# A change to a kernel

A Trainium2 kernel in raw Bass. Each change is traced through the code before it is run; then its result is given, and at the end why.

## The inputs

From the reference program:

~~~python
D_MODEL = 1024
BATCH = 1
SEQ = 1024
DEPTH = 2
N_A_LAYERS = DEPTH // 2
N_B_LAYERS = DEPTH - N_A_LAYERS
SSM_WIDTH = D_MODEL
GROUP = 16
N_GROUPS = SSM_WIDTH // GROUP
STATE = 64
DT_MIN = 1e-3
DT_MAX = 1e-1
N_HEADS = 16
HEAD_DIM = D_MODEL // N_HEADS
ATTN_WIDTH = N_HEADS * HEAD_DIM
Q_BLOCK = 128
EPS = 1e-6
GRID_W = 64
CTX_LEN = 256
NORM_EPS = 1e-6
ROPE_BASE = 10000.0
NEG_INF = -1e30
A_HEADS = 8
A_KV_HEADS = 2
A_HEAD_DIM = 64
WINDOW = 128
A_BLOCK = 128
B_WIDTH = 512
B_GROUPS = 4
B_CHUNK = 128
C_HEADS = 8
C_Q_LORA = 384
C_KV_LORA = 256
C_NOPE = 64
C_ROPE = 32
C_V = 64
C_BLOCK = 128
D_WIDTH = 512
D_CONV = 3
N_EXPERTS = 16
EXPERT_FF = 1024
EC_FACTOR = 2
A_Q_W = A_HEADS * A_HEAD_DIM
A_KV_W = A_KV_HEADS * A_HEAD_DIM
EVEN_CTX_COLS = 2 * A_KV_W
EVEN_IN = EVEN_CTX_COLS + A_Q_W + 2 * B_WIDTH
EVEN_OUT = A_Q_W + B_WIDTH
ODD_CTX_COLS = C_KV_LORA + C_ROPE
ODD_IN = ODD_CTX_COLS + C_Q_LORA + 3 * D_WIDTH
ODD_OUT = C_HEADS * C_V + D_WIDTH
N_ODD = DEPTH // 2
def setup_inputs(seed=0):
    out = dict(first_inputs(seed))
    for name, value in second_inputs(seed + 1).items():
        if name != "x":
            out[name + "_2"] = value
    return out
def setup_inputs(seed=0):
    import zlib
    import numpy as np
    out = dict(_drawn_inputs(seed))
    spreads = {}
    factors = {'a_norm_g': 8.0,
     'a_mod_b': 6.313,
     'a_A_re': 8.0,
     'a_b_glu': 8.0,
     'kv_norm_g': 8.0,
     'kv_mod_b': 8.0,
     'k_norm_g': 8.0,
     'b_norm_g': 8.0,
     'b_mod_b': 5.692,
     'q_norm_g': 8.0,
     'ctx_2': 3.312,
     'mod_b_2': 3.663,
     'norm2_g_2': 3.68,
     'ev_sink_2': 64.0,
     'ev_sgu_norm_g_2': 22.418,
     'ev_sgu_b_2': 11.843,
     'od_q_norm_g_2': 8.0,
     'od_w_uq_2': 3.658,
     'od_kv_norm_g_2': 8.0,
     'od_conv_w_2': 3.23}
    for name, (base, spread) in spreads.items():
        noise = np.random.default_rng([zlib.crc32(name.encode()), seed]).standard_normal(out[name].shape)
        drawn = base * np.exp(spread * noise) if base else spread * noise
        out[name] = jnp.asarray(drawn.astype(out[name].dtype))
    for name, factor in factors.items():
        out[name] = (out[name] * factor).astype(out[name].dtype)
    return out
~~~

## The kernel

This version passes the check below. Parts that the changes do not touch are left out, as marked.

~~~python
import math
import numpy as np
import concourse.bass as bass
from concourse import mybir
from contextlib import ExitStack
F32 = mybir.dt.float32
U32 = mybir.dt.uint32
I32 = mybir.dt.int32
ACT = mybir.ActivationFunctionType
ALU = mybir.AluOpType
AXX = mybir.AxisListType.X
P = 128
D = 1024
SEQ = 1024
KT = D // P
NT = SEQ // P
CTX = 256
NTC = NT + CTX // P
NTOK = SEQ + CTX
EPS = 1e-6
NEG = -1e30
GROUPS, STATE, GRP = 64, 64, 16
T_CH = 8
NCH = SEQ // T_CH
NPAIR = GROUPS // 2
SEG_L = 8
N_SEG = NCH // SEG_L
HD = 64
HB = 16
HW_ = 8
HC = 8
QKC = 96
NE = 16
CAP = 2 * SEQ // NE
CAPC = 2 * CTX // NE
# ... lines 36 to 57 left out
MC_A, MC_KV, MC_B, MC_L = 0, 24, 40, 64
V_C, V_LAT, V_CTX = 0, 1, 2
C_ID, C_ONE, C_TRI, C_CAUSAL, C_PREV = range(5)
GS_A, GS_KV, GS_B, GS_1L0, GS_1C0, GS_2L0, GS_2C0, GS_1L1, GS_1C1, GS_2L1 = range(10)
class Link:
    def __init__(self, eng, sem):
        self.eng, self.sem, self.n = eng, sem, 0
# ... lines 65 to 68 left out
class Core:
    def __init__(self, nc, ctx, io):
        self.nc, self.io = nc, io
        def sb(name, shape, dt=F32):
            return ctx.enter_context(nc.sbuf_tensor(name, shape, dt))
        self.ring = sb("w_ring", [P, RING, TILE])
        self.arena = sb("arena", [P, 38400])
        self.consts = sb("consts", [P, 5, P])
        self.modcol = sb("modcol", [P, 160, 3])
        self.gs = sb("gs", [P, 10, KT])
        self.gains = sb("gains", [P, 7, KT])
        self.cols = sb("cols", [P, 40])
        self.small = sb("small", [P, 900])
        self.psum = ctx.enter_context(nc.psum_tensor("psum", [P, 8, 512], F32))
        self.bank = [self.psum[:, i, :] for i in range(8)]
        self.loaded = [ctx.enter_context(nc.semaphore(f"w_loaded{i}")) for i in range(RING)]
        self.ctx = ctx
        self.scratch = {}
        self.of_block = []
# ... lines 88 to 93 left out
    def at(self, off, *shape):
        n = int(np.prod(shape))
        assert off + n <= 38400, (off, shape)
        v = self.arena[:, off:off + n]
        if len(shape) == 1:
            return v
        names = [f"a{i}" for i in range(len(shape))]
        return v.rearrange(f"p ({' '.join(names)}) -> p {' '.join(names)}",
                           **{a: s for a, s in zip(names[1:], shape[1:])})
    def const(self, i):
        return self.consts[:, i, :]
    def sems(self, prefix, names):
        new = [self.nc.alloc_semaphore(f"{prefix}_{n}") for n in names.split()]
        self.of_block += new
        return new
# ... lines 109 to 120 left out
    def shift(self, col, variant):
        return lambda k: self.modcol[:, col + k, variant:variant + 1]
    def gain(self, g):
        return lambda k: self.gs[:, g, k:k + 1]
A_V, A_S, A_U, A_Y, A_M = 0, 9216, 17472, 26624, 34816
# ... lines 126 to 138 left out
        last = cr.nc.tensor.matmul(bank[g:g + 32, :], cs[:, 4 * k:4 * k + 32], w[:, k, :],
                                   start=(k < 4), stop=(k >= 4))
# ... lines 141 to 143 left out
        last = cr.nc.tensor.matmul(dst[:, 3 * j:3 * j + 3], mrow[:, j * P:(j + 1) * P], sel[:, 0:3], start=True, stop=True)
# ... lines 145 to 150 left out
    for g, gain, col, var in gains:
        ln(nc.vector.scalar_tensor_tensor(cr.gs[:, g, :], cr.modcol[:, col:col + 8, var], 1.0, cr.gains[:, gain, :], ALU.add, ALU.mult))
def block_mods_and_tables(cr):
    nc, io = cr.nc, cr.io
    s_c, s_row, s_tr, s_used, s_sel, s_dve, s_in, s_e, s_ed, s_v, s_bd, s_g, s_kmm, s_kst, s_kd0, s_kd1, s_gt, s_gte, s_zd = cr.sems(
        "mod", "c_loaded row_copied transposed tile_used selector dve in_loaded act dve_for_act v_done bd_done g_done k_mm k_staged k_stored0 k_stored1 g_transposed g_copied zeros_stored")
# ... lines 157 to 165 left out
    c_r, c_i, b_r, b_i, bb_r, bb_i = [tabs[:, i] for i in range(6)]
# ... lines 167 to 177 left out
    half = NPAIR // 2
    K_AT = 8
    with nc.Block() as block:
# ... lines 181 to 266 left out
        def _(dve):
# ... lines 268 to 307 left out
            bc = lambda v: v.unsqueeze(2).broadcast_to([P, NPAIR, GRP])
# ... lines 309 to 342 left out
            i16 = b_i[0:two, 0].unsqueeze(1).broadcast_to([two, NPAIR, GRP])
            d16 = dcol[0:two, :].unsqueeze(2).broadcast_to([two, NPAIR, GRP])
            tt(Dd[0:two], i16, d16, ALU.mult).then_inc(s_bd, 1)
# ... lines 346 to 372 left out
                    if t % 2:
                        k_evict(4 * m + t // 2)
# ... lines 375 to 389 stand in the diff
        if to is None:
            self.free(act, n)
            to = self.xn[n % 2]
        elif n:
            act.wait_ge(self.ss, n)
        self.cr.nc.scalar.activation(to, self.src(self.tiles[n]), ACT.Square, accum_out=self.stat[:, 0, n:n + 1]).then_inc(self.ss, 1)
    def free(self, act, n):
        if n >= 2:
            act.wait_ge(self.tr, 2 * (n - 1))
            if self.store:
                act.wait_ge(self.st[n % 2], 16 * (n // 2))
    def normed(self, act, n):
        nc = self.cr.nc
        act.wait_ge(self.var, n + 1)
        nc.scalar.activation(self.stat[:, 2, n:n + 1], self.stat[:, 1, n:n + 1], ACT.Sqrt).then_inc(self.std, 1)
        act.wait_ge(self.rst, n + 1)
# ... lines 406 to 432 stand in the diff
                                                   self.xn[n % 2][:, k * P:(k + 1) * P], self.cr.const(C_ID))
            last.then_inc(self.tr, 1)
    def keep(self, eng):
        for n, i in enumerate(self.tiles):
            eng.wait_ge(self.xnr, n + 1)
# ... lines 438 to 443 stand in the diff
        self.full, self.empty = cr.sems(prefix, "product_ready product_taken")
        self.cr, self.n = cr, 0
# ... lines 446 to 459 left out
        last = cr.nc.tensor.matmul(bank_ap, l, r, start=(k == 0), stop=(k == len(pairs) - 1))
    last.then_inc(un.full, 1)
    un.n += 1
def block_a_in(cr):
    nc, io = cr.nc, cr.io
    uT, zT = cr.dram("u_T", [D, SEQ]), cr.dram("z_T", [D, SEQ])
    st0, st1, u_in = cr.sems("ain", "stored0 stored1 u_loaded")
    x_in = cr.sems("ain", "x_loaded0 x_loaded1 x_loaded2 x_loaded3")
    st = (st0, st1)
    hT = cr.at(A_U, KT, SEQ)
    xa = cr.at(A_S, NT, D)
# ... lines 471 to 477 stand in the diff
    with nc.Block() as block:
        @block.sync
        def _(sp):
            for q in range(4):
                sp.dma_start(xa[:, 2 * q:2 * q + 2], io["x"].rearrange("b (c t) d -> (b c) t d", t=T_CH)[:, 2 * q:2 * q + 2]).then_inc(x_in[q], 16)
# ... lines 483 to 506 left out
        def _(pool):
            for u in range(NU):
                m, h = 4 * (u // 8) + u % 4, u // 4 % 2
                dst = (uT if m < KT else zT)[(m % KT) * P:(m % KT + 1) * P, h * 512:(h + 1) * 512]
                pool.wait_ge(un.empty, u + 1)
                pool.dma_start(dst, stage[:, u % 2]).then_inc(st[u % 2], 16)
            for s in range(2):
# ... lines 514 to 523 stand in the diff
            for i in range(4):
                fol.pe(pe, i)
            for t in range(4):
                cr.wait_w(pe, W_AIN + t)
# ... lines 528 to 534 stand in the diff
                        if t == 0 and h == 0:
                            fol.pe(pe, 4 + m)
def block_ssm(cr):
    nc = cr.nc
    Kd = cr.dram("k_lags", [GRP, GROUPS, 2 * P])
    m0, m1, b_full, b_empty, s_link, s_scan, y_full, y_empty, v_used, v_row, v_tr = cr.sems(
# ... lines 541 to 543 left out
    S = cr.at(A_SS, 2, NPAIR, SCOL)
# ... lines 545 to 548 left out
    sm = cr.small
# ... lines 550 to 556 left out
    with nc.Block() as block:
# ... lines 558 to 634 left out
        def _(dve):
# ... lines 636 to 658 left out
            half = NPAIR // 2
# ... lines 660 to 682 left out
def gate_diag(cr, diag, col, variant, sem):
    for k in range(KT):
        last = cr.nc.vector.tensor_scalar(diag[:, k * P:(k + 1) * P], cr.const(C_ID), cr.shift(col, variant)(k), None, ALU.mult)
    last.then_inc(sem, 1)
def gate_rows(cr, diag, banks, sem):
    for k in range(KT):
        last = cr.nc.tensor.matmul(cr.bank[banks[k // 4]][:, (k % 4) * P:(k % 4 + 1) * P], cr.const(C_ONE),
                                   diag[:, k * P:(k + 1) * P], start=True, stop=True)
    last.then_inc(sem, 1)
def X(cr):
    return cr.at(0, NTC, D)
def block_a_out(cr):
    nc, io = cr.nc, cr.io
    zT = cr.dram("z_T", [D, SEQ])
    x_in, z0, z1, t_full, t_empty, sg, s_l, s_g, d_ok, g_mm, g_ok = cr.sems(
# ... lines 698 to 702 left out
    Y = cr.at(A_Y, T_CH, D)
    zs = cr.at(34816, 2, SEQ)
    gate = cr.at(36864, D)
    diag = cr.at(8192, D)
    tmp = cr.at(37888, 512)
    un = Units(cr, "aout")
# ... lines 709 to 715 stand in the diff
        @block.sync
        def _(sp):
            sp.dma_start(Xr[:, 0:NT], io["x"].rearrange("b (i p) d -> (b p) i d", p=P)).then_inc(x_in, 16)
# ... lines 719 to 729 left out
        def _(pe):
            pe.wait_ge(d_ok, 1)
# ... lines 732 to 757 left out
        def _(act):
            act.wait_ge(g_mm, 1)
            for b in range(2):
                nc.scalar.activation(gate[:, b * 512:(b + 1) * 512], cr.bank[6 + b][:, :], ACT.Copy).then_inc(g_ok, 1)
            for u in range(16):
                m, h = u // 2, u % 2
                act.wait_ge(un.full, u + 1)
# ... lines 765 to 771 stand in the diff
            gate_diag(cr, diag, MC_A + 16, V_C, d_ok)
            for v in range(16):
# ... lines 774 to 788 left out
            dve.wait_ge(g_ok, 2)
            for i in range(NT):
                for t in range(2):
                    residual_add(cr, dve, ln, un, 16 + 2 * i + t, tmp, gate[:, t * 512:(t + 1) * 512], Xr[:, i, t * 512:(t + 1) * 512],
# ... lines 793 to 799 stand in the diff
    cr.nc.vector.tensor_tensor(tmp, un.bank(u), gate, ALU.mult).then_inc(un.empty, 1)
    dve.wait_ge(un.empty, u + 1)
    last = cr.nc.vector.tensor_tensor(x, x, tmp, ALU.add)
    if fin is None:
        ln(last)
    else:
        last.then_inc(fin, 1)
def block_heads(cr, name, w0, h_at, head_col, scale, dst_T, dst_rows, rows_func, forget, z_T=False, ahead=None):
    nc, io = cr.nc, cr.io
    hT_d, rows_d = cr.dram(dst_T, [D, SEQ]), cr.dram(dst_rows, [D, SEQ] if z_T else [SEQ, D])
    sq, red, var, std, rst, scaled, turned, placed, link = cr.sems(
        name, "squared reduced variance std rstd scaled turned placed dve")
    st, kst_ = cr.sems(name, "stored0 stored1"), cr.sems(name, "t_stored0 t_stored1")
    nxt, = cr.sems(name, "next_loaded")
    raw = cr.at(18432, NT, D)
    hT = cr.at(h_at, KT, SEQ)
# ... lines 816 to 820 left out
    if forget:
        f_in, f_mm, f_x, f_e, f_l, f_ls, f_cum, f_row, f_st = cr.sems(
# ... lines 823 to 828 left out
    with nc.Block() as block:
        @block.sync
        def _(sp):
            if forget:
                sp.dma_start(fw, io["f_w"]).then_inc(f_in, 16)
                sp.dma_start(fb, io["f_b"].broadcast_to([P, HB])).then_inc(f_in, 16)
# ... lines 835 to 982 left out
    def __init__(self, a, b, keys, terms):
        self.a, self.b, self.keys, self.terms = a, b, keys, terms
class Step:
    def __init__(self, pair, q, pieces, pv, o):
        self.pair, self.q, self.pieces, self.pv, self.o = pair, q, pieces, pv, o
        self.groups = [list(range(n, min(n + 4, len(pv)))) for n in range(0, len(pv), 4)]
        self.width = pieces[-1].b
A_OT = 10240
def attention(cr, name, steps, loads, pre, late, s_buf, t_buf, r_buf, sink=None, gate=None, own=None, prep=None):
    nc = cr.nc
    qk, mx, pr, tra, trb, tea, teb, inv, pv, rc, ev, link, lt, own_ok, gated = cr.sems(
        name, "scores maxima probs turned0 turned1 placed0 placed1 inverses products scales outputs dve late_loaded own_masks gated")
    ld = cr.sems(name, "loaded0 loaded1")
    tr, te = (tra, trb), (tea, teb)
# ... lines 997 to 1005 left out
    sm = cr.small
# ... lines 1007 to 1010 left out
    on_act = lambda s, h: h == 0 or s % 2 == 1
# ... lines 1012 to 1018 left out
    def place(eng, copy, s, g, h):
        G = goff[s] + g
        n = len(steps[s].groups[g])
        eng.wait_ge(tr[h], G + 1)
        copy(t_buf[:, h, G % 2, 0:n * P], cr.bank[4 + h][:, 0:n * P]).then_inc(te[h], 1)
# ... lines 1024 to 1233 left out
A_H = 20480
def block_out(cr, name, w0, nt, gates, tiles, col, router=None, homes=(A_OT, A_H)):
    nc, io = cr.nc, cr.io
    d_ok, g_mm, g_ok, link, x_in, r_in, lg, lg_ok = cr.sems(name, "diag gate_mm gate_copied dve ctx_loaded w_loaded logits logits_copied")
    OT = cr.at(homes[0], KT, nt * P)
    hT = cr.at(homes[1], KT, NTOK)
    gate = cr.at(30720, 2, D)
    diag = cr.at(32768, 2, D)
# ... lines 1242 to 1244 left out
    kind = {None: (GS_1L0, GS_1C0), 0: (GS_2L0, GS_2C0), 1: (GS_2L1, GS_2L1)}[router]
    xn_d = cr.dram("xn_rows", [NTOK, D])
    def ready(eng, i):
        if i < nt:
# ... lines 1249 to 1260 stand in the diff
        groups = [(a, min(a + 4, nt)) for a in range(0, nt, 4)]
    with nc.Block() as block:
        @block.sync
        def _(sp):
            if lead:
                sp.dma_start(Xr[:, NT:NTC], io["ctx"].rearrange("b (i p) d -> (b p) i d", p=P)).then_inc(x_in, 16)
            if router is not None:
                sp.dma_start(rw, io["router"][:, router]).then_inc(r_in, 16)
            sp.wait_ge(un.full, 2 * nt)
            for t in range(2):
                cr.load_w(sp, w0 + t + RING)
# ... lines 1272 to 1274 left out
                fol.keep(pool)
        @block.tensor
        def _(pe):
# ... lines 1278 to 1284 stand in the diff
                    c = 32 * (k % 4)
                    last = nc.tensor.matmul(cr.bank[7][c:c + 32, 0:(b - a) * P], rw[:, k], hT[:, k, a * P:b * P],
                                            start=(k < 4), stop=(k >= 4), skip_group_check=True)
                last.then_inc(lg, 1)
            for i in range(nt):
                for t in range(2):
                    if i == 0:
# ... lines 1292 to 1302 stand in the diff
                    if groups[g][1] == i - 1:
                        if g == 0:
                            pe.wait_ge(g_ok, 2 * len(gates))
                        logits(g)
            fol.pe(pe, len(tiles) - 1)
            for g in range(len(groups)):
                if groups[g][1] >= nt - 1:
                    logits(g)
        @block.scalar
        def _(act):
            def copy_logits(g):
                a, b = groups[g]
                act.wait_ge(lg, g + 1)
                nc.scalar.activation(lgs[:, a * P:b * P], cr.bank[7][:, 0:(b - a) * P], ACT.Copy).then_inc(lg_ok, 1)
            for n in range(len(gates)):
# ... lines 1318 to 1330 stand in the diff
            ln = Link(dve, link)
# ... lines 1332 to 1351 stand in the diff
def block_bout(cr):
    block_out(cr, "bout", W_BOUT, NT, [(MC_B + 16, V_C)], [NT, NT + 1] + list(range(NT)), MC_L)
def variant(lat, ctx):
    return lambda i: lat if i < NT else ctx
def rope(nc, ln, x1, x2, cos, sin, o1, o2, ta, tb):
    tt = nc.vector.tensor_tensor
# ... lines 1358 to 1363 left out
def block_ein(cr):
    nc, io = cr.nc, cr.io
    kT, qT, v_d, s_T = (cr.dram(n, s_) for n, s_ in (("ek_T", [P, NTOK]), ("eq_T", [512, NTOK]), ("ev_rows", [NTOK, P]), ("s_T", [512, NTOK])))
    c_in, link, turned, placed, v_st, s_bn, s_std, s_vn, s_mm, s_s = cr.sems(
        "ein", "tables_loaded dve turned placed v_stored moments std v_normed mixed gated")
    kst_, sst_ = cr.sems("ein", "t_stored0 t_stored1"), cr.sems("ein", "s_stored0 s_stored1")
    nxt, = cr.sems("ein", "next_loaded")
    ahead = window_loads(cr, None) + window_loads(cr, 0) + window_loads(cr, 1)
    hT = cr.at(A_H, KT, NTOK)
# ... lines 1373 to 1389 left out
    with nc.Block() as block:
# ... lines 1391 to 1406 left out
        def _(pool):
            pool.wait_ge(un.empty, NTC)
            pool.dma_start(v_d.rearrange("(i p) c -> p i c", p=P), raw[:, :, 640:768]).then_inc(v_st, 16)
            for v in range(15):
                c, (a, b) = v // 3, GROUPS_T[v % 3]
                dst = kT if c == 0 else qT[(c - 1) * P:c * P, :]
# ... lines 1413 to 1542 left out
def block_window(cr):
# ... lines 1544 to 1551 left out
    for p in range(g):
        for i in range(NTC):
            pieces, pv, w = [], [], 0
            if i < NT:
                b0, b1 = max(i - 1, 0), min(i + 1, NT - 1) + 1
                w, lo = (b1 - b0) * P, (b0 - i + 1) * P
# ... lines 1558 to 1570 left out
              prep=lambda ln: ln(nc.vector.tensor_scalar(sinks[:, 1], sinks[:, 0], -1.0, None, ALU.mult)))
def block_eout(cr):
# ... lines 1573 to 1597 stand in the diff
        def _(pe):
            for i in range(nt):
                last = nc.tensor.transpose(cr.bank[i // 4][:, (i % 4) * P:(i % 4 + 1) * P], lgs[:, i * P:(i + 1) * P], cr.const(C_ID))
# ... lines 1601 to 1660 stand in the diff
    name = f"moe{l}"
    n = CAP + CAPC if l == 0 else CAP
    parts = [(0, CAP, V_LAT)] + ([(CAP, n, V_CTX)] if l == 0 else [])
    TY = 2 * len(parts)
# ... lines 1665 to 1667 left out
    a_r, a_e, b_r, b_e, t_r, t_e, c_r, c_e, gx, sc = cr.sems(
# ... lines 1669 to 1676 left out
    src, dst = (xg, xgc), (yr, yrc)
    rows = (P, CAPC)
    sm = cr.small
# ... lines 1680 to 1685 left out
    def half(bank):
        return cr.bank[bank][:, 0:2 * n].rearrange("p (c n) -> p c n", c=2)
    with nc.Block() as block:
        @block.sync
        def _(sp):
            def refill(e):
                for j, (sem, k) in enumerate(((a_r, 2), (b_r, 2), (a_r, 4), (b_r, 4), (c_r, 2), (c_r, 4))):
                    sp.wait_ge(sem, 4 * e + k)
# ... lines 1694 to 1833 left out
        def _(dve):
            ts = nc.vector.tensor_scalar
            def place(units, e):
                for kind, v, at in units:
                    dve.wait_ge(t_r, at + 1)
                    bank = cr.bank[TBANK[v % 2]]
                    if kind == "y":
                        p, h = v // 2, v % 2
                        if v == 0 and not (isinstance(e, int) and e == 1):
                            dve.wait_ge(sc, GX * (e - 1))
                        r = rows[p]
                        g = gts[p][0:r, e - 1:e] if isinstance(e, int) else gts[p][0:r, bass.ds(e - 1, 1)]
                        last = ts(dst[p][0:r, h * 512:(h + 1) * 512], bank[0:r, :], g, None, ALU.mult)
                    else:
                        for c in range(2):
                            k = 2 * v + c
                            for a, b, var in parts:
                                gc = gcol + (var == V_CTX)
                                last = ts(xT[:, k, a:b], half(TBANK[v % 2])[:, c, a:b], cr.gain(gc)(k), cr.shift(scol, var)(k), ALU.mult, ALU.add)
                    last.then_inc(t_e, 1)
            def hidden(e, first):
                for v in range(first, first + 2):
                    dve.wait_ge(a_e, 4 * e + (v + 1))
                    dve.wait_ge(b_r, 4 * e + (v + 1))
                    nc.vector.tensor_tensor(hid[:, 2 * v:2 * v + 2], sa[:, v % 2], half(2 + v % 2), ALU.mult).then_inc(b_e, 1)
# ... lines 1859 to 1872 left out
def block_oin(cr):
    nc, io = cr.nc, cr.io
    x_d, c_T = cr.dram("x_rows", [NTOK, D]), cr.dram("c_T", [512, NTOK])
    t_in, link, s_ss, s_var, s_std, s_hh, s_cv = cr.sems(
        "oin", "tables_loaded dve squares variance std products conv")
    c_st = cr.sems("oin", "c_stored0 c_stored1")
    x_in = cr.sems("oin", "x_loaded0 x_loaded1 x_loaded2 x_loaded3 x_loaded4")
    Xr = X(cr)
    raw, rawq = cr.at(O_RAW, NTC, 288), cr.at(O_RAWQ, NT, 384)
    hT = cr.at(16192, KT, NTOK)
# ... lines 1883 to 1885 left out
    junk = cr.at(35652, 2, 384)
    tab = cr.at(36420, NT, 2, 16)
    hh = cr.at(36676, SEQ)
    st = cr.small[:, 360:440].rearrange("p (n i) -> p n i", n=4)
# ... lines 1890 to 1897 stand in the diff
    with nc.Block() as block:
        @block.sync
        def _(sp):
            for q in range(5):
                sp.dma_start(Xr[:, 2 * q:2 * q + 2], x_d.rearrange("(i p) d -> p i d", p=P)[:, 2 * q:2 * q + 2]).then_inc(x_in[q], 16)
            sp.dma_start(tab, io["rope_c"]).then_inc(t_in, 16)
# ... lines 1904 to 1912 left out
        def _(pe):
            fol.pe(pe, 0)
            fol.pe(pe, 1)
            for t, n, cnt in ((0, 288, NTC), (1, 384, NT)):
                cr.wait_w(pe, W_OIN + t)
# ... lines 1918 to 1924 stand in the diff
            for t in range(2, 5):
                cr.wait_w(pe, W_OIN + t)
                w = cr.w(W_OIN + t)
                for m in range(4):
                    for h in range(2):
                        product(cr, pe, un, un.bank(un.n), [(w[:, k, m * P:(m + 1) * P], hT[:, k, h * 512:(h + 1) * 512]) for k in range(KT)])
        @block.scalar
        def _(act):
# ... lines 1933 to 1936 left out
            for u in range(NRW):
# ... lines 1938 to 1946 left out
                nc.scalar.activation(junk[:, u % 2, 0:n], un.bank(u)[:, 0:n], ACT.Square, accum_out=st[:, 0, u:u + 1]).then_inc(s_ss, 1)
# ... lines 1948 to 1950 left out
            for v in range(24):
                s_, h = v // 2, v % 2
                m, kind = s_ // 3, s_ % 3
# ... lines 1954 to 1956 left out
                if kind == 0 and m >= 2:
                    act.wait_ge(s_cv, m - 1)
                to = (gb[:, m % 2], gc[:, m % 2], hh)[kind]
                nc.scalar.activation(to[:, h * 512:(h + 1) * 512], un.bank(NRW + v), ACT.Copy).then_inc(un.empty, 1)
        @block.vector
# ... lines 1962 to 1973 stand in the diff
            dve.wait_ge(s_std, 1)
            ln(nc.vector.reciprocal(st[:, 3, 0:NRW], st[:, 2, 0:NRW]))
            dve.wait_ge(un.empty, NRW)
            for i in range(NTC):
                ts(raw[:, i, 0:256], raw[:, i, 0:256], st[:, 3, i:i + 1], None, ALU.mult)
# ... lines 1979 to 2005 left out
def block_oup(cr):
    nc, io = cr.nc, cr.io
    qT, kN, kr_d, v_d = (cr.dram(n, s_) for n, s_ in (
        ("oq_T", [HC * QKC, SEQ]), ("ok_T", [512, NTOK]), ("okr_T", [32, NTOK]), ("ov_rows", [NTOK, 512])))
    t_in, link, turned, placed, q_ok, tq, pq, kr_st = cr.sems("oup", "tables_loaded dve turned placed q_rows q_turned q_placed kr_stored")
    st_, qst_ = cr.sems("oup", "stored0 stored1"), cr.sems("oup", "q_stored0 q_stored1")
    nxt, = cr.sems("oup", "next_loaded")
# ... lines 2013 to 2022 left out
    turns = [(lambda i, c=c: raw[:, i, c * P:(c + 1) * P], ckvT[:, c], a, b, 10 + c) for c in range(2) for a, b in G3]
# ... lines 2024 to 2027 left out
    with nc.Block() as block:
        @block.sync
        def _(sp):
            sp.dma_start(tab, io["rope_c"]).then_inc(t_in, 16)
            sp.wait_ge(placed, len(turns))
            sp.dma_start(kr_d[:, :], krT[0:32]).then_inc(kr_st, 16)
# ... lines 2034 to 2040 stand in the diff
                        sp.wait_ge(st_[k], 16 * (7 - k))
                    for to, of in ahead:
# ... lines 2043 to 2062 left out
        def _(pe):
            for v, (src, dst, a, b, g) in enumerate(turns):
                if v >= 2:
                    pe.wait_ge(placed, v - 1)
# ... lines 2067 to 2069 left out
                last.then_inc(turned, 1)
            pe.wait_ge(placed, len(turns))
# ... lines 2072 to 2099 left out
        def _(act):
            for u in range(NQ):
                act.wait_ge(un.full, u + 1)
                nc.scalar.activation(qrow[:, u // 2, (u % 2) * 384:(u % 2 + 1) * 384], un.bank(u)[:, 0:384], ACT.Copy,
                                     scale=QKC ** -0.5).then_inc(un.empty, 1)
# ... lines 2105 to 2178 left out
    nc, io = cr.nc, cr.io
    x_d = cr.dram("x_rows", [NTOK, D])
    g_in, ss, var, std, rst, done, st = cr.sems("final", "g_loaded squares variance std rstd done stored")
# ... lines 2182 to 2186 left out
    junk = cr.at(11264, 2, D)
# ... lines 2188 to 2223 left out
def program(nc, io, out, debug=None):
    with ExitStack() as ctx:
        cr = Core(nc, ctx, io)
        cr.out = out
# ... lines 2228 to 2232 left out
def _tiles(w, cols=512):
# ... lines 2234 to 2246 left out
def lay_out(i):
# ... lines 2248 to 2257 left out
    def moe(l):
        for n in range(NE):
            w1, w3, w2 = (_tiles(i[f"exp_{w}_2"][l, n]) for w in ("w1", "w3", "w2"))
# ... lines 2261 to 2269 left out
    kv = i["od_w_ukv_2"][0].reshape(256, HC, 2, HD).transpose(0, 2, 1, 3).reshape(2, P, 1024)
# ... lines 2271 to 2304 left out
    a["final_g"] = i["final_g_2"].reshape(1, D)
    a.update(shape_constants())
    return {k: np.ascontiguousarray(v) for k, v in a.items()}
def shape_constants():
# ... lines 2309 to 2314 stand in the diff
        inv = (np.float32(10000.0) ** (-np.arange(n, dtype=np.float32) / n)).astype(np.float32)
        pos = np.arange(SEQ)
        row, col = (pos // 64).astype(np.float32), (pos % 64).astype(np.float32)
        ang = np.concatenate([row[:, None] * inv, col[:, None] * inv], 1).astype(np.float32)
        t = np.stack([np.cos(ang), np.sin(ang)], 1).astype(np.float32)
        a[name] = np.ascontiguousarray(t.reshape(NT, P, 2, rot // 2).transpose(1, 0, 2, 3))
    return a
def kernel(**inputs):
# ... lines 2323 to 2326 left out
    io = {k: nc.dram_tensor(f"in_{k}", v.shape, F32, kind="ExternalInput").ap() for k, v in arrays.items()}
# ... lines 2328 to 2331 left out
~~~

## The check

Each version is built for the chip and then run in the instruction-level simulator with its race detector on. The run must end, and the outputs must be finite and agree with the reference within bounds. A version can fail by a data race, a semaphore race, a deadlock, NaN or inf, wrong values, a read of memory that it has not written, or a refusal by the build. The simulator fills memory that was never written with NaN and refuses most reads of bytes that still belong to an earlier tile.

## Change 1, to the kernel above

~~~diff
--- before.py
+++ after.py
@@ -375,15 +375,13 @@
             dve.wait_ge(s_tr, N_MOD0)
             mod_finish(cr, ln, psM, modb[:, 0:4 * N_MOD0], 0, 4 * N_MOD0, ((GS_A, 0, MC_A + 8, V_C), (GS_KV, 1, MC_KV + 8, V_C), (GS_B, 2, MC_B + 8, V_C)))
 class Follow:
-    def __init__(self, cr, prefix, tiles, src, xn, outs, stat, ready, store=None, junk=None):
-        (self.fin, self.ss, self.var, self.std, self.rst, self.xnr, self.tr, self.ev, self.st0, self.st1) = cr.sems(
-            prefix + "_follow", "summed squares variance std rstd normed turned placed kept0 kept1")
-        self.cr, self.tiles, self.src, self.xn, self.outs, self.ready, self.store = cr, tiles, src, xn, outs, ready, store
+    def __init__(self, cr, prefix, tiles, src, xn, on_dve, on_act, stat, ready, store=None, junk=None):
+        (self.fin, self.ss, self.var, self.std, self.rst, self.xnr, self.tr, self.evd, self.eva, self.st0, self.st1) = cr.sems(
+            prefix + "_follow", "summed squares variance std rstd normed turned placed_dve placed_act kept0 kept1")
+        self.cr, self.tiles, self.src, self.xn, self.ready, self.store = cr, tiles, src, xn, ready, store
+        self.on_dve, self.on_act = on_dve, on_act
         self.stat = stat.rearrange("p (j n) -> p j n", j=4)
         self.st, self.junk = (self.st0, self.st1), junk
-    def act(self, act, n):
-        self.squares(act, n)
-        self.normed(act, n)
     def squares(self, act, n):
         self.ready(act, self.tiles[n])
         to = self.junk
@@ -406,27 +404,40 @@
         if self.junk is not None:
             self.free(act, n)
         nc.scalar.activation(self.xn[n % 2], self.src(self.tiles[n]), ACT.Copy, scale=self.stat[:, 3, n:n + 1]).then_inc(self.xnr, 1)
-    def dve_stats(self, dve, n):
-        nc = self.cr.nc
+    def act_tile(self, act, n):
+        nc, i = self.cr.nc, self.tiles[n]
+        for h, dst, gain, shift in self.on_act:
+            act.wait_ge(self.tr, 2 * n + h + 1)
+            for q in range(4):
+                k = 4 * h + q
+                last = nc.scalar.activation(dst(k, i), self.cr.bank[h][:, q * P:(q + 1) * P], ACT.Identity,
+                                            bias=shift(i)(k), scale=gain(i)(k))
+            last.then_inc(self.eva, 1)
+    def dve_var(self, dve, n):
         dve.wait_ge(self.ss, n + 1)
-        nc.vector.tensor_scalar(self.stat[:, 1, n:n + 1], self.stat[:, 0, n:n + 1], 1.0 / D, EPS, ALU.mult, ALU.add).then_inc(self.var, 1)
+        self.cr.nc.vector.tensor_scalar(self.stat[:, 1, n:n + 1], self.stat[:, 0, n:n + 1], 1.0 / D, EPS, ALU.mult, ALU.add).then_inc(self.var, 1)
+    def dve_rst(self, dve, n):
         dve.wait_ge(self.std, n + 1)
-        nc.vector.reciprocal(self.stat[:, 3, n:n + 1], self.stat[:, 2, n:n + 1]).then_inc(self.rst, 1)
+        self.cr.nc.vector.reciprocal(self.stat[:, 3, n:n + 1], self.stat[:, 2, n:n + 1]).then_inc(self.rst, 1)
     def dve_tile(self, dve, n):
         nc, i = self.cr.nc, self.tiles[n]
-        for h in range(2):
+        for h, dst, gain, shift in self.on_dve:
             dve.wait_ge(self.tr, 2 * n + h + 1)
             for q in range(4):
                 k = 4 * h + q
-                for dst, gain, shift in self.outs:
-                    last = nc.vector.tensor_scalar(dst(k, i), self.cr.bank[h][:, q * P:(q + 1) * P],
-                                                   gain(i)(k), shift(i)(k), ALU.mult, ALU.add)
-            last.then_inc(self.ev, 1)
+                last = nc.vector.tensor_scalar(dst(k, i), self.cr.bank[h][:, q * P:(q + 1) * P],
+                                               gain(i)(k), shift(i)(k), ALU.mult, ALU.add)
+            last.then_inc(self.evd, 1)
+    def placed(self, pe, n, half=None):
+        for sem, work in ((self.evd, self.on_dve), (self.eva, self.on_act)):
+            mine = [j for j, w in enumerate(work) if half in (None, w[0])]
+            if mine:
+                pe.wait_ge(sem, len(work) * n + mine[-1] + 1)
     def pe(self, pe, n):
         pe.wait_ge(self.xnr, n + 1)
         for h in range(2):
             if n:
-                pe.wait_ge(self.ev, 2 * n + h - 1)
+                self.placed(pe, n - 1, h)
             for q in range(4):
                 k = 4 * h + q
                 last = self.cr.nc.tensor.transpose(self.cr.bank[h][:, q * P:(q + 1) * P],
@@ -438,6 +449,8 @@
             eng.dma_start(self.store(i), self.xn[n % 2]).then_inc(self.st[n % 2], 16)
         for s in range(2):
             eng.wait_ge(self.st[s], 16 * ((len(self.tiles) + 1 - s) // 2))
+def both(*out):
+    return [(0, *out), (1, *out)]
 LBANK = (2, 3, 4, 5)
 class Units:
     def __init__(self, cr, prefix):
@@ -471,7 +484,7 @@
     stage = cr.at(A_M + 2048, 2, 512)
     un = Units(cr, "ain")
     fol = Follow(cr, "ain", list(range(NT)), lambda i: xa[:, i], [cr.at(A_M, D), cr.at(A_M + D, D)],
-                 [(lambda k, i: hT[:, k, i * P:(i + 1) * P], lambda i: cr.gain(GS_A), lambda i: cr.shift(MC_A, V_C))],
+                 both(lambda k, i: hT[:, k, i * P:(i + 1) * P], lambda i: cr.gain(GS_A), lambda i: cr.shift(MC_A, V_C)), [],
                  cr.small[:, 300:332], lambda eng, i: eng.wait_ge(x_in[i // 2], 16), junk=cr.score_view(3, 2))
     U = cr.at(A_UU, GROUPS, NCH)
     NU = 32
@@ -514,10 +527,14 @@
                 pool.wait_ge(st[s], 16 * NU // 2)
         @block.vector
         def _(dve):
-            fol.dve_stats(dve, 0)
+            for n in range(2):
+                fol.dve_var(dve, n)
+            fol.dve_rst(dve, 0)
             for i in range(NT):
+                if i + 2 < NT:
+                    fol.dve_var(dve, i + 2)
                 if i + 1 < NT:
-                    fol.dve_stats(dve, i + 1)
+                    fol.dve_rst(dve, i + 1)
                 fol.dve_tile(dve, i)
         @block.tensor
         def _(pe):
@@ -528,7 +545,7 @@
                 w = cr.w(W_AIN + t)
                 for h in range(2):
                     if t == 0:
-                        pe.wait_ge(fol.ev, 2 * (4 * h + 4))
+                        fol.placed(pe, 4 * h + 3)
                     for m in range(4):
                         product(cr, pe, un, un.bank(un.n), [(w[:, k, m * P:(m + 1) * P], hT[:, k, h * 512:(h + 1) * 512])
                                                             for k in range(KT)])
@@ -709,7 +726,7 @@
     hkv, hbq = cr.at(A_HKV, KT, SEQ), cr.at(A_HBQ, KT, SEQ)
     place = lambda h, g, c: (lambda k, i: h[:, k, i * P:(i + 1) * P], lambda i: cr.gain(g), lambda i: cr.shift(c, V_C))
     fol = Follow(cr, "aout", list(range(NT)), lambda i: Xr[:, i], [cr.at(34816, D), cr.at(35840, D)],
-                 [place(hkv, GS_KV, MC_KV), place(hbq, GS_B, MC_B)], cr.small[:, 300:332],
+                 both(*place(hkv, GS_KV, MC_KV)), both(*place(hbq, GS_B, MC_B)), cr.small[:, 300:332],
                  lambda eng, i: eng.wait_ge(fol.fin, i + 1))
     bglu = cr.cols[:, 0:8]
     with nc.Block() as block:
@@ -765,7 +782,11 @@
                 nc.scalar.activation(y3[:, m, h * 512:(h + 1) * 512], un.bank(u), ACT.Sigmoid, bias=bglu[:, m:m + 1]).then_inc(sg, 1)
             act.wait_ge(s_g, 16)
             for i in range(NT):
-                fol.act(act, i)
+                if i:
+                    fol.act_tile(act, i - 1)
+                fol.squares(act, i)
+                fol.normed(act, i)
+            fol.act_tile(act, NT - 1)
         @block.vector
         def _(dve):
             ln = Link(dve, s_l)
@@ -793,7 +814,8 @@
                                  fol.fin if t else None)
                 if i:
                     fol.dve_tile(dve, i - 1)
-                fol.dve_stats(dve, i)
+                fol.dve_var(dve, i)
+                fol.dve_rst(dve, i)
             fol.dve_tile(dve, NT - 1)
 def residual_add(cr, dve, ln, un, u, tmp, gate, x, fin):
     dve.wait_ge(un.full, u + 1)
@@ -1249,12 +1271,13 @@
             eng.wait_ge(fol.fin, i + 1)
         else:
             eng.wait_ge(x_in, 16)
+    dst = (lambda k, i: hT[:, k, i * P:(i + 1) * P], variant(cr.gain(kind[0]), cr.gain(kind[1])),
+           variant(cr.shift(col, V_LAT), cr.shift(col, V_CTX)))
     fol = Follow(cr, name, tiles, lambda i: Xr[:, i], [cr.at(35840, D), cr.at(36864, D)],
-                 [(lambda k, i: hT[:, k, i * P:(i + 1) * P], variant(cr.gain(kind[0]), cr.gain(kind[1])),
-                   variant(cr.shift(col, V_LAT), cr.shift(col, V_CTX)))], cr.small[:, 300:340], ready,
+                 [(0, *dst)], [(1, *dst)], cr.small[:, 300:340], ready,
                  store=None if router is None else lambda i: xn_d[i * P:(i + 1) * P, :])
     lead = len(tiles) - nt
-    turns = [[n for n in ([0] if i == 0 and lead else [1, 2] if i == 1 and lead else [i + lead - 1]) if n >= 0] for i in range(nt)]
+    turns = [[], [0], [1, 2], [3, 4]] + [[i + 1] for i in range(4, nt)] if lead else [[i - 1] if i else [] for i in range(nt)]
     groups = []
     if router is not None:
         rw, lgs = cr.at(37888, KT, 32), router_logits(cr)
@@ -1278,7 +1301,7 @@
             def logits(g):
                 a, b = groups[g]
                 pe.wait_ge(r_in, 16)
-                pe.wait_ge(fol.ev, 2 * b)
+                fol.placed(pe, b - 1)
                 if g:
                     pe.wait_ge(lg_ok, g)
                 for k in range(KT):
@@ -1292,11 +1315,11 @@
                         cr.wait_w(pe, w0 + t)
                     w = cr.w(w0 + t)
                     product(cr, pe, un, un.bank(un.n), [(OT[:, k, i * P:(i + 1) * P], w[:, k, :]) for k in range(KT)])
-                if i < len(gates):
-                    pe.wait_ge(d_ok, i + 1)
-                    if i:
-                        pe.wait_ge(g_ok, 2 * i)
-                    gate_rows(cr, diag[:, i], (6, 7), g_mm)
+                    if i == 0 and t < len(gates):
+                        pe.wait_ge(d_ok, t + 1)
+                        if t:
+                            pe.wait_ge(g_ok, 2 * t)
+                        gate_rows(cr, diag[:, t], (6, 7), g_mm)
                 for n in turns[i]:
                     fol.pe(pe, n)
                 for g in range(len(groups)):
@@ -1318,13 +1341,20 @@
                 act.wait_ge(g_mm, n + 1)
                 for b in range(2):
                     nc.scalar.activation(gate[:, n, b * 512:(b + 1) * 512], cr.bank[6 + b][:, :], ACT.Copy).then_inc(g_ok, 1)
-            for n in range(len(tiles)):
-                fol.act(act, n)
+            for n in range(lead):
+                fol.squares(act, n)
+                fol.normed(act, n)
+            for i in range(nt):
+                for n in turns[i]:
+                    fol.act_tile(act, n)
                 for g in range(len(groups)):
-                    if groups[g][1] == n - 1:
+                    if groups[g][1] == i - 1:
                         copy_logits(g)
+                fol.squares(act, i + lead)
+                fol.normed(act, i + lead)
+            fol.act_tile(act, len(tiles) - 1)
             for g in range(len(groups)):
-                if groups[g][1] >= len(tiles) - 1:
+                if groups[g][1] >= nt - 1:
                     copy_logits(g)
         @block.vector
         def _(dve):
@@ -1332,20 +1362,17 @@
             for n, (c, var) in enumerate(gates):
                 gate_diag(cr, diag[:, n], c, var, d_ok)
             for n in range(lead):
-                fol.dve_stats(dve, n)
+                fol.dve_var(dve, n)
+                fol.dve_rst(dve, n)
             dve.wait_ge(g_ok, 2 * len(gates))
             for i in range(nt):
                 for t in range(2):
                     residual_add(cr, dve, ln, un, 2 * i + t, tmp, gate[:, 1 if i >= NT else 0, t * 512:(t + 1) * 512],
                                  Xr[:, i, t * 512:(t + 1) * 512], fol.fin if t else None)
-                if i > 1 or not lead:
-                    for n in turns[i]:
-                        fol.dve_tile(dve, n)
-                    fol.dve_stats(dve, i + lead)
-                else:
-                    fol.dve_stats(dve, i + lead)
-                    for n in turns[i]:
-                        fol.dve_tile(dve, n)
+                for n in turns[i]:
+                    fol.dve_tile(dve, n)
+                fol.dve_var(dve, i + lead)
+                fol.dve_rst(dve, i + lead)
             fol.dve_tile(dve, len(tiles) - 1)
 def router_logits(cr):
     return cr.at(32768, NTOK)
@@ -1573,25 +1600,29 @@
     block_out(cr, "eout", W_EOUT, NTC, [(MC_L + 16, V_LAT), (MC_L + 16, V_CTX)], list(range(NTC)), MC_L + 24, 0, (A_H, A_OT))
 S_IX, S_IXC, S_GT, S_GTC = 500, 516, 532, 548
 def block_router(cr, l):
-    nc = cr.nc
+    nc, io = cr.nc, cr.io
     nt = NTC if l == 0 else NT
     name = f"router{l}"
     x_d = cr.dram("x_rows", [NTOK, D])
-    x_st, lg, s_m, s_e, tr, link, tk, ix = cr.sems(name, "x_stored logits shifted exp turned dve chosen columns")
+    x_st, j_in, lg, s_z, s_m, s_e, tr, link, tk, lists, ix, turned_b, merged = cr.sems(
+        name, "x_stored flip_loaded logits padding shifted exp turned dve chosen lists_copied columns flipped merged")
     Xr = X(cr)
     lgs = router_logits(cr)
     o = 22528
-    lr = cr.at(o + 4000, nt, NE)
-    af = cr.at(o + 128, nt, NE)
-    mx, sm = cr.at(o + 300, nt), cr.at(o + 320, nt)
-    w0, w1 = cr.at(o + 512, NTOK), cr.at(o + 512 + NTOK, NTOK)
-    nv = CAP + CAPC
-    vals = cr.at(o + 3200, nv)
-    idx = cr.at(o + 3400, nv).bitcast(U32)
-    idf = cr.at(o + 3600, nv)
+    af = cr.at(o, 4, 3, 32)
+    lr, ex = cr.at(o + 400, nt, NE), cr.at(o + 2820, nt, NE)
+    mx, sm = cr.at(o + 600, nt), cr.at(o + 620, nt)
+    w0, w1 = cr.at(o + 1024, 512), cr.at(o + 1536, 512)
+    vals, idf = cr.at(o + 2048, P), cr.at(o + 2176, P)
+    idx = cr.at(o + 2304, P).bitcast(U32)
+    cols = cr.at(o + 2432, 2, 96)
+    mask, diff = cr.at(o + 2624, NE), cr.at(o + 2640, NE)
+    flip = cr.at(o + 2688, P)
+    parts = 96 if l == 0 else 64
     with nc.Block() as block:
         @block.sync
         def _(sp):
+            sp.dma_start(flip, io["flip"]).then_inc(j_in, 16)
             sp.dma_start(x_d.rearrange("(i p) d -> p i d", p=P)[:, 0:nt], Xr[:, 0:nt]).then_inc(x_st, 16)
             sp.wait_ge(x_st, 16)
         @block.tensor
@@ -1601,60 +1632,74 @@
                 if i % 4 == 3 or i == nt - 1:
                     last.then_inc(lg, 1)
             pe.wait_ge(s_m, 2)
-            for i in range(nt):
-                last = nc.tensor.transpose(cr.bank[3 + i // 4][0:NE, (i % 4) * P:(i % 4 + 1) * P], af[:, i], cr.const(C_ID))
+            for q in range(4):
+                last = nc.tensor.transpose(cr.bank[3][0:parts, q * P:(q + 1) * P], af[:, q].rearrange("p g e -> p (g e)")[:, 0:parts], cr.const(C_ID))
             last.then_inc(tr, 1)
             pe.wait_ge(tk, 1)
-            i16 = cr.const(C_ID)[0:NE, 0:NE]
-            last = nc.tensor.transpose(cr.bank[6][:, 0:NE], idf[0:NE, 0:CAP], i16)
-            last = nc.tensor.transpose(cr.bank[6][:, NE:2 * NE], vals[0:NE, 0:CAP], i16)
-            if l == 0:
-                last = nc.tensor.transpose(cr.bank[6][0:CAPC, 2 * NE:3 * NE], idf[0:NE, CAP:nv], i16)
-                last = nc.tensor.transpose(cr.bank[6][0:CAPC, 3 * NE:4 * NE], vals[0:NE, CAP:nv], i16)
+            for n, v in enumerate((idf, vals)):
+                last = nc.tensor.transpose(cr.bank[4][:, P * n:P * n + parts], v[0:parts], cr.const(C_ID)[0:parts, 0:parts])
             last.then_inc(ix, 1)
+            pe.wait_ge(j_in, 16)
+            pe.wait_ge(lists, 1)
+            nc.tensor.matmul(cr.bank[5][:, 0:2 * NE], flip, cols[:, :, 32:32 + NE], start=True, stop=True).then_inc(turned_b, 1)
         @block.scalar
         def _(act):
             act.wait_ge(s_m, 1)
-            nc.scalar.activation(af, af, ACT.Exp).then_inc(s_e, 1)
+            nc.scalar.activation(ex, ex, ACT.Exp).then_inc(s_e, 1)
         @block.vector
         def _(dve):
             ln = Link(dve, link)
             tt, ts = nc.vector.tensor_tensor, nc.vector.tensor_scalar
+            nc.vector.memset(af, 0.0).then_inc(s_z, 1)
+            if l == 0:
+                dve.wait_ge(s_z, 1)
+                ln(nc.vector.memset(af[:, 2:4, 2, 0:NE], -1.0))
             for b in range((nt + 3) // 4):
                 n = min(4, nt - 4 * b)
                 dve.wait_ge(lg, b + 1)
                 ln(nc.vector.tensor_reduce(lr[:, 4 * b:4 * b + n], cr.bank[b][:, 0:n * P].rearrange("p (i s e) -> p i e s", s=4, e=32)[:, :, 0:NE], AXX, ALU.add))
             bc = lambda v: v.unsqueeze(2).broadcast_to([P, nt, NE])
             ln(nc.vector.tensor_reduce(mx, lr, AXX, ALU.max))
-            tt(af, lr, bc(mx), ALU.subtract).then_inc(s_m, 1)
+            tt(ex, lr, bc(mx), ALU.subtract).then_inc(s_m, 1)
             dve.wait_ge(s_e, 1)
-            ln(nc.vector.tensor_reduce(sm, af, AXX, ALU.add))
+            ln(nc.vector.tensor_reduce(sm, ex, AXX, ALU.add))
             ln(nc.vector.reciprocal(sm, sm))
-            tt(af, af, bc(sm), ALU.mult).then_inc(s_m, 1)
+            dve.wait_ge(s_z, 1)
+            if l == 0:
+                tt(af[:, 0:2, 2, 0:NE], ex[:, NT:NTC], bc(sm)[:, NT:NTC], ALU.mult)
+            four = lambda v: v[:, 0:NT].rearrange("p (g q) e -> p g q e", g=2)
+            tt(af.rearrange("p q g e -> p g q e")[:, 0:2, :, 0:NE], four(ex), four(bc(sm)), ALU.mult).then_inc(s_m, 1)
             dve.wait_ge(tr, 1)
-            for b in range((nt + 3) // 4):
-                n = min(4, nt - 4 * b) * P
-                ln(nc.vector.tensor_copy(w0[0:NE, b * 512:b * 512 + n], cr.bank[3 + b][0:NE, 0:n]))
-            for lo, n, at, cap in ((0, SEQ, 0, CAP), (SEQ, CTX, CAP, CAPC))[:2 - l]:
-                a, b = w0[0:NE, lo:lo + n], w1[0:NE, lo:lo + n]
-                for r in range(cap // 8):
-                    v8, i8 = vals[0:NE, at + 8 * r:at + 8 * r + 8], idx[0:NE, at + 8 * r:at + 8 * r + 8]
-                    ln(nc.vector.max(v8, a))
-                    ln(nc.vector.max_index(i8, v8, a))
-                    ln(nc.vector.match_replace(b, v8, a, -1.0))
-                    a, b = b, a
-            nn = nv if l == 0 else CAP
-            ln(nc.vector.tensor_copy(idf[0:NE, 0:nn], idx[0:NE, 0:nn]))
+            ln(nc.vector.tensor_copy(w0[0:parts], cr.bank[3][0:parts]))
+            a, b = w0[0:parts], w1[0:parts]
+            for r in range(CAP // 8):
+                v8, i8 = vals[0:parts, 8 * r:8 * r + 8], idx[0:parts, 8 * r:8 * r + 8]
+                ln(nc.vector.max(v8, a))
+                nc.vector.max_index(i8, v8, a)
+                ln(nc.vector.match_replace(b, v8, a, -1.0))
+                a, b = b, a
+            ln(nc.vector.tensor_copy(idf[0:parts], idx[0:parts]))
+            ln(ts(idf[32:64], idf[32:64], 512.0, None, ALU.add))
             if l == 0:
-                ln(ts(idf[0:NE, CAP:nv], idf[0:NE, CAP:nv], float(SEQ), None, ALU.add))
-            nc.vector.tensor_copy(mx[0:NE, 0:1], idf[0:NE, 0:1]).then_inc(tk, 1)
+                ln(ts(idf[64:96], idf[64:96], float(SEQ), None, ALU.add))
+            nc.vector.tensor_copy(mask[:, 0:1], vals[:, 0:1]).then_inc(tk, 1)
             dve.wait_ge(ix, 1)
             sm_ = cr.small
-            ln(nc.vector.tensor_copy(sm_[:, S_IX:S_IX + NE].bitcast(U32), cr.bank[6][:, 0:NE]))
-            ln(nc.vector.tensor_copy(sm_[:, S_GT:S_GT + NE], cr.bank[6][:, NE:2 * NE]))
+            nc.vector.tensor_copy(cols[:, :, 0:parts], cr.bank[4][:, 0:2 * P].rearrange("p (n c) -> p n c", n=2)[:, :, 0:parts]).then_inc(lists, 1)
             if l == 0:
-                ln(nc.vector.tensor_copy(sm_[0:CAPC, S_IXC:S_IXC + NE].bitcast(U32), cr.bank[6][0:CAPC, 2 * NE:3 * NE]))
-                ln(nc.vector.tensor_copy(sm_[0:CAPC, S_GTC:S_GTC + NE], cr.bank[6][0:CAPC, 3 * NE:4 * NE]))
+                dve.wait_ge(lists, 1)
+                nc.vector.tensor_copy(sm_[0:CAPC, S_IXC:S_IXC + NE].bitcast(U32), cols[0:CAPC, 0, 64:64 + NE])
+                ln(nc.vector.tensor_copy(sm_[0:CAPC, S_GTC:S_GTC + NE], cols[0:CAPC, 1, 64:64 + NE]))
+            dve.wait_ge(turned_b, 1)
+            b_i, b_v = cr.bank[5][:, 0:NE], cr.bank[5][:, NE:2 * NE]
+            a_i, a_v = cols[:, 0, 0:NE], cols[:, 1, 0:NE]
+            tt(mask, a_v, b_v, ALU.is_ge)
+            ln(tt(diff, a_i, b_i, ALU.subtract))
+            tt(sm_[:, S_GT:S_GT + NE], a_v, b_v, ALU.max)
+            ln(tt(diff, diff, mask, ALU.mult))
+            ln(tt(diff, diff, b_i, ALU.add))
+            nc.vector.tensor_copy(sm_[:, S_IX:S_IX + NE].bitcast(U32), diff).then_inc(merged, 1)
+            dve.wait_ge(merged, 1)
 def block_moe(cr, l):
     nc = cr.nc
     w0 = W_MOE0 if l == 0 else W_MOE1
@@ -1890,8 +1935,8 @@
     tmp = [cr.small[:, 560 + 80 * n:640 + 80 * n] for n in range(4)]
     un = Units(cr, "oin")
     fol = Follow(cr, "oin", list(range(NTC)), lambda i: Xr[:, i], [cr.at(26432, D), cr.at(26432 + D, D)],
-                 [(lambda k, i: hT[:, k, i * P:(i + 1) * P], variant(cr.gain(GS_1L1), cr.gain(GS_1C1)),
-                   variant(cr.shift(MC_L + 48, V_LAT), cr.shift(MC_L + 48, V_CTX)))], cr.small[:, 300:340],
+                 both(lambda k, i: hT[:, k, i * P:(i + 1) * P], variant(cr.gain(GS_1L1), cr.gain(GS_1C1)),
+                      variant(cr.shift(MC_L + 48, V_LAT), cr.shift(MC_L + 48, V_CTX))), [], cr.small[:, 300:340],
                  lambda eng, i: eng.wait_ge(x_in[i // 2], 16), junk=cr.score_view(3, 2))
     NRW = NTC + NT
     convw = lambda s_, m: cr.cols[:, 15 + 4 * s_ + m:16 + 4 * s_ + m]
@@ -1918,7 +1963,7 @@
                 w = cr.w(W_OIN + t)
                 for i in range(cnt):
                     if t == 0:
-                        pe.wait_ge(fol.ev, 2 * i + 2)
+                        fol.placed(pe, i)
                     product(cr, pe, un, un.bank(un.n)[:, 0:n], [(hT[:, k, i * P:(i + 1) * P], w[:, k, 0:n]) for k in range(KT)])
                     if t == 0 and i + 2 < NTC:
                         fol.pe(pe, i + 2)
@@ -1962,12 +2007,14 @@
         def _(dve):
             ln = Link(dve, link)
             tt, ts, stt = nc.vector.tensor_tensor, nc.vector.tensor_scalar, nc.vector.scalar_tensor_tensor
-            fol.dve_stats(dve, 0)
-            fol.dve_stats(dve, 1)
+            for n in range(2):
+                fol.dve_var(dve, n)
+                fol.dve_rst(dve, n)
             for i in range(NTC):
+                fol.dve_tile(dve, i)
                 if i + 2 < NTC:
-                    fol.dve_stats(dve, i + 2)
-                fol.dve_tile(dve, i)
+                    fol.dve_var(dve, i + 2)
+                    fol.dve_rst(dve, i + 2)
             dve.wait_ge(s_ss, NRW)
             ts(st[:, 1, 0:NTC], st[:, 0, 0:NTC], 1.0 / 256, EPS, ALU.mult, ALU.add)
             ts(st[:, 1, NTC:NRW], st[:, 0, NTC:NRW], 1.0 / 384, EPS, ALU.mult, ALU.add).then_inc(s_var, 1)
@@ -2034,7 +2081,7 @@
             sp.wait_ge(un.full, NQ)
             cr.load_w(sp, W_UQ + RING)
             for v in range(16):
-                if v == 9:
+                if v == 13:
                     sp.wait_ge(kr_st, 16)
                     for k in range(2):
                         sp.wait_ge(qst_[k], 16 * 2)
@@ -2309,6 +2356,7 @@
     q, k = np.meshgrid(np.arange(P), np.arange(P), indexing="ij")
     consts = np.stack([np.eye(P), np.ones((P, P)), q <= k, np.where(k <= q, 0.0, NEG), np.where(k >= q, 0.0, NEG)], 1)
     a = {"consts": consts.astype(np.float32), "zeros": np.zeros((GRP, GROUPS, P), np.float32),
+         "flip": np.eye(P, dtype=np.float32)[::-1],
          "band": np.concatenate([consts[:, 4], np.zeros((P, P)), consts[:, 3], np.zeros((P, 2 * P))], 1).astype(np.float32)}
     for name, rot in (("rope_a", 64), ("rope_c", 32)):
         n = rot // 4
~~~

### Trace

1. Hunks in order.
- `Follow`: `ev` splits into `evd`/`eva`; new `act_tile` (ScalarE reads banks 0/1), `dve_var`, `dve_rst`, `placed`; `pe` waits via `placed`; helper `both`.
- `block_a_in`: all placement on DVE; variance runs two tiles ahead; `placed(pe, 4*h+3)`.
- `block_a_out`: `hkv` on DVE and `hbq` on ACT, both halves each; new ACT loop.
- `block_out`: bank 0 on DVE, bank 1 on ACT; new `turns`; `gate_rows` moved into `i == 0`; ACT and DVE loops reordered.
- `block_router`: new layout at `o = 22528`, `flip` load, half-wise top-k, merge through banks 3, 4, 5.
- `block_oin`: `both(...)`, reordered DVE loop.
- `block_oup`: prefetch point `v == 9` becomes `v == 13`.
- `shape_constants`: `flip`.

2. `placed` counts. With `both` on DVE, `len(work) = 2`. `placed(pe, n-1, h)` waits `evd >= 2(n-1)+h+1 = 2n+h-1`, the old value. In `ain`, `placed(pe, 4h+3)` gives `2(4h+3)+2 = 8h+8`, equal to the old `2*(4h+4)`. In `oin`, `placed(pe, i)` gives `2i+2`. In `block_out`, each list has length 1: `h=0` waits `evd >= n`, `h=1` waits `eva >= n`, and `placed(pe, b-1)` waits both `>= b`. The counts agree.

3. `block_a_out`, banks 0 and 1. The constructor gets `both(*place(hkv, ...)), both(*place(hbq, ...))`. So `on_dve` and `on_act` each hold h = 0 and h = 1.
- DVE, tile n: `dve.wait_ge(self.tr, 2 * n + h + 1)`, then four `tensor_scalar` reading `self.cr.bank[h][:, q * P:(q + 1) * P]`.
- ACT, tile n: `act.wait_ge(self.tr, 2 * n + h + 1)`, then four `activation` reading the same `self.cr.bank[h]` slices, all 128 partitions.

Does anything order the two engines on bank h?
- Tile 0: ACT runs `squares(0)`, `normed(0)` (`xnr = 1`), then `act_tile(0)`, waiting only `tr >= 1`. DVE runs `dve_rst(0)`, the two `residual_add` of i = 1, then `dve_tile(0)`, waiting `tr >= 1`. ACT's reads raise `eva`, which only `placed` on PE waits for. From `dve_rst(0)` on, DVE's waits before `dve_tile(0)` are `un.full`, `un.empty`, `link`, `std >= 1`; the `std` increment comes before `act_tile(0)` on ACT. ACT's last wait on DVE is `rst >= 1`, which comes before `dve_tile(0)`. Neither order exists.
- Middle tile 4: the same, both on `tr >= 9` and `tr >= 10`. `dve_var(5)` waits `ss >= 6`, which follows `act_tile(4)`, but it stands after `dve_tile(4)`.
- Last tile: `fol.act_tile(act, NT - 1)` and `fol.dve_tile(dve, NT - 1)` both sit directly behind tile 7's statistics. Both are released by `tr = 15`, then `tr = 16`. Here the reads start together.

The Trainium skill, page "PSUM — Partial Sum Buffer", states that any two different engines on one bank and quadrant at once raise a collision, a ScalarE read against a VectorE read included. It also warns that colliding readers get wrong data. This is an unordered PSUM bank conflict on banks 0 and 1, on all eight tiles.

4. `block_a_out` progress. `pe(n)` needs `xnr >= n+1`, then `evd` and `eva >= 2n+h-1`. ACT issues `act_tile(i-1)` before `normed(i)`; DVE issues `dve_tile(i-1)` before `dve_var(i)`. No cycle appears in the printed lines. The PE loop of this block is left out. `free` waits `tr >= 2(n-1)`, already met.

5. `block_a_in` DVE order: `var0, var1, rst0, var2, rst1, tile0`. `var2` needs `ss >= 3` before `rst1`, so ACT must issue `squares(2)` before its wait on `rst >= 2`. The ACT lines (483 to 506) are left out, so a cycle cannot be shown or excluded. The `oin` ACT lines 1933 to 1946 are also left out. There the new order `tile(0), var(2), rst(2)` needs `tr >= 2` from `fol.pe(pe, 0)`, which needs only `normed(0)`, fed by `rst(0)` issued earlier.

6. `block_out` with `lead = 2` (bout, nt = 8). `turns = [[], [0], [1,2], [3,4], [5], [6], [7], [8]]`, final tile 9.
- ACT at i = 1: `act_tile(0)` needs `pe(0)`, which needs `xnr >= 1`.
- ACT at i = 1: `squares(3)` calls `free`, `tr >= 4`, so `pe(1)` at PE's i = 2. `pe(1)` needs `evd >= 1` (DVE i = 1, before `var(3)`) and `eva >= 1`. It is met, provided the products of i = 2 proceed; their slot wait is left out, and four banks in `LBANK` need only the residuals of i = 0.
- ACT at i = 0: `squares(2)` needs `tr >= 2`, from `pe(0)` at PE's i = 1, after products 2 and 3, which fit the four banks. Met.
- PE at i = 3: `pe(3)` needs `xnr >= 4`, from ACT i = 1. `pe(4)` needs ACT i = 2, after `act_tile(2)`. `pe(2)` needs `evd >= 2` from DVE i = 2, after `rst(3)`, which needs `squares(3)`, met above.
No cycle. DVE reads only bank 0 and ACT only bank 1, so step 3 does not repeat here.

7. `block_out` gates and logits. For two gates: t = 1 waits `g_ok >= 2` before rewriting banks 6/7; ACT copies gates first. `logits(0)` waits `g_ok >= 2*len(gates)` before bank 7. `copy_logits` uses the same condition `groups[g][1] == i - 1` as PE. `logits(g)` at i = b+1 needs `eva >= b`, from `act_tile(b-1)` at ACT's i = b. Closed.

8. Router space. `af` 0–384, `lr` 400–560, `mx` 600, `w0/w1` 1024–2048, `vals/idf/idx` 2048–2432, `cols` 2432–2624, `mask/diff` to 2656, `flip` 2688–2816, `ex` 2820–2980. Disjoint.

9. Router ordering. `memset(af)` is followed by `wait_ge(s_z, 1)`. The context product precedes the `s_m` increment on the same in-order engine. `max_index` has no link of its own, but the following `ln(match_replace)` covers it. `mask[:, 0:1]` copies `vals[:, 0:1]` on 128 partitions, while `max` writes only `0:parts`. Partitions 96–127 (64–127 for l = 1) hold arena bytes written by earlier blocks, since `A_H = 20480` with `KT*NTOK` covers offset 24576; `mask` is then overwritten by `is_ge`. The merge pairs a descending list with a flipped one, giving the top 128. Each `tt` has one PSUM input. The `flip` matmul waits `j_in` and `lists`. No fault is shown.

10. `block_oup`: the prefetch moves later, behind the same waits; the surrounding lines are left out.

11. Forecast. The fault the printed lines show is step 3: ScalarE and VectorE read banks 0 and 1 of `block_a_out` on the same `tr` counts with no order between them, on every tile, and together on tile 7. It comes early in the program. The possible cycle in step 5 rests on unseen lines and ranks below it. The expected first failure is a PSUM bank conflict.

Verdict before the run: it fails with a data race (chance of passing: 35 in 100).

### Result

The version failed with a data race.

~~~text
PsumBankConflict: PSUM bank conflict (core 0): DVE READ(psum) and the earlier Activation READ(psum) both use PSUM bank 0, partitions 0-31, and nothing orders them: the earlier instruction is Activation instruction #213 and engine DVE is only synchronized with Activation instructions through #209.
Prior Instruction I-3989 : ACT Activation out=[dt.float32@arena_set+13312:[[38400, 128], [1, 128]]] in=[dt.float32@psum_set+384:[[4096, 128], [1, 128]], dt.float32@modcol_set+129:[[480, 128], [1, 1]], dt.float32@gs_set+19:[[80, 128], [1, 1]], 0] func=ActivationFunctionType.Identity  update:S[aout_follow_placed_act]++1
Current Instruction I-4261 : DVE TensorScalarPtr wait:S[aout_follow_turned]>=1 out=[dt.float32@arena_set+26624:[[38400, 128], [1, 128]]] in=[dt.float32@psum_set:[[4096, 128], [1, 128]], dt.float32@gs_set+8:[[80, 128], [1, 1]], dt.float32@modcol_set+72:[[480, 128], [1, 1]]] op0=AluOpType.mult reverse0=False op1=AluOpType.add reverse1=False apply_transpose=False is_tensor_scalar_addr=False is_scalar_tensor_tensor=False is_tensor_tensor_scan=False negate_second_output=False 
~~~

## Trying a fix

Step 3 found it: Activation I-3989 and DVE I-4261 are block_a_out's tile 0 reads of bank 0, ordered only through Activation #209, before #213. Repair: one reader per bank, as block_out has; ordering both engines on each bank would serialize the work the change split.

~~~diff
--- before.py
+++ after.py
@@ -727,5 +727,6 @@
     place = lambda h, g, c: (lambda k, i: h[:, k, i * P:(i + 1) * P], lambda i: cr.gain(g), lambda i: cr.shift(c, V_C))
     fol = Follow(cr, "aout", list(range(NT)), lambda i: Xr[:, i], [cr.at(34816, D), cr.at(35840, D)],
-                 both(*place(hkv, GS_KV, MC_KV)), both(*place(hbq, GS_B, MC_B)), cr.small[:, 300:332],
+                 [(0, *place(hkv, GS_KV, MC_KV)), (0, *place(hbq, GS_B, MC_B))],
+                 [(1, *place(hkv, GS_KV, MC_KV)), (1, *place(hbq, GS_B, MC_B))], cr.small[:, 300:332],
                  lambda eng, i: eng.wait_ge(fol.fin, i + 1))
     bglu = cr.cols[:, 0:8]
~~~

DVE now reads only bank 0 and ACT only bank 1, each for both outputs. The lists keep length 2, so placed makes PE wait evd >= 2n before bank 0 and eva >= 2n before bank 1, after both reads. ACT newly writes half of hkv, behind s_g and rst. No wait cycle shows. The remaining risk is a later fault that the first hid, in block_out, the router or the left-out oin and oup lines. Chance of passing: 82 in 100.

The patched version passed the check.

The run confirms the cause: with one reader per bank the check passes, though the patched version was not run on a chip. It cures the fault and keeps the split of placement. PE now waits for `2 * n` on one engine's semaphore. "No wait cycle shows" also rests on the PE loop of `block_a_out`, which is left out. "would serialize the work" is too strong: order on each bank still lets the engines read different banks at once. No run tested the other hunks alone.

## Why change 1 failed

The rule stands in the Trainium skill's "PSUM — Partial Sum Buffer": two different engines may not access one bank and quadrant at once, two readers included. Before the change only `dve_tile` read banks 0 and 1 in the printed lines of `block_a_out`, so `Follow` had no second reader there. A chip would be harmed when the reads overlap: that page reports status 1004 and wrong data for colliding readers (not run).

The trace in hindsight. Step 3 decided the case. One sentence of step 9 is too strong: "Each `tt` has one PSUM input" should say at most one, since `tt(diff, diff, mask, ALU.mult)` has none. Steps 4, 5, 6 and 10 leaned on left-out lines (the PE loop of `block_a_out`, the ScalarE loops of `ain` and `oin`, the product slot wait, the surroundings of the prefetch). The patched version differs from the failing one only in the `aout` lists, so the possible cycle of step 5 does not occur in the simulator. The read of `vals[:, 0:1]` on 128 partitions in step 9 also stands in the patched version, and the check does not object to it.

To carry over. When PSUM evacuation is split between ScalarE and VectorE, list the banks each engine reads. Split by bank or by quadrant, not by destination alone, or order the two engines with a semaphore: a shared wait on the producer does not order two readers of one bank and quadrant.
